# A change to a kernel

A Trainium2 kernel in raw Bass. Each change is traced through the code before it is run; then its result is given, and at the end why.

## The inputs

From the reference program:

~~~python
D_MODEL = 1024
BATCH = 1
SEQ = 1024
DEPTH = 1
N_META = 16
CHUNK = 128
Q_BLOCK = 128
PAD = CHUNK - N_META
D_SSD = 2 * D_MODEL
SSD_HEAD_DIM = 64
H_SSD = D_SSD // SSD_HEAD_DIM
SSD_GROUPS = 4
D_STATE = 128
CONV_K = 4
CONV_DIM = D_SSD + 2 * SSD_GROUPS * D_STATE
H_ATT = 16
ATT_HEAD_DIM = 64
D_ATT = H_ATT * ATT_HEAD_DIM
N_COLS = D_SSD + CONV_DIM + H_SSD + D_ATT + 3 * D_ATT + H_ATT + 2 * D_MODEL
EPS = 1e-6
PLE_DIM = 256
HEAD_DIM = 64
DIFF_HEADS = 4
DIFF_QK = 2 * HEAD_DIM
DIFF_V = 2 * HEAD_DIM
DIFF_WIDTH = DIFF_HEADS * DIFF_V
DIL_HEADS = 8
DIL_WIDTH = DIL_HEADS * HEAD_DIM
DIL_PATTERNS = ((128, 1), (512, 4), (2048, 16))
MIX_WIDTH = DIFF_WIDTH + DIL_WIDTH
NORM_EPS = 1e-6
MASK_VALUE = -1e30
IN_SPLIT_SIZES = (
    DIFF_HEADS * DIFF_QK,
    DIFF_HEADS * DIFF_QK,
    DIFF_WIDTH,
    DIL_WIDTH,
    DIL_WIDTH,
    DIL_WIDTH,
    MIX_WIDTH,
)
IN_WIDTH = sum(IN_SPLIT_SIZES)
_drawn_inputs = setup_inputs
def setup_inputs(seed=0):
    out = dict(first_inputs(seed))
    for name, value in second_inputs(seed + 1).items():
        if name != "x":
            out[name + "_2"] = value
    return out
def setup_inputs(seed=0):
    import zlib
    import numpy as np
    out = dict(_drawn_inputs(seed))
    spreads = {}
    factors = {'mix_norm_g_2': 6.635,
     'diff_q_norm_g_2': 8.0,
     'diff_k_norm_g_2': 8.0,
     'lambda_q1_2': 6.07,
     'lambda_k1_2': 4.399,
     'lambda_k2_2': 3.909,
     'diff_sub_norm_g_2': 8.0,
     'dil_q_norm_g_2': 8.0,
     'dil_k_norm_g_2': 8.0,
     'ple_norm_g_2': 8.0}
    for name, (base, spread) in spreads.items():
        noise = np.random.default_rng([zlib.crc32(name.encode()), seed]).standard_normal(out[name].shape)
        drawn = base * np.exp(spread * noise) if base else spread * noise
        out[name] = __import__('jax').numpy.asarray(drawn.astype(out[name].dtype))
    for name, factor in factors.items():
        out[name] = (out[name] * factor).astype(out[name].dtype)
    return out
~~~

## The kernel

This version passes the check below. Parts that the changes do not touch are left out, as marked.

~~~python
import concourse.bass as bass
from concourse import mybir
from contextlib import ExitStack
import math
F32 = mybir.dt.float32
F32R = mybir.dt.float32r
BF16 = mybir.dt.bfloat16
ALU = mybir.AluOpType
ACT = mybir.ActivationFunctionType
P = 128
D = 1024
T = 1024
META = 16
L = META + T
KT = D // P
# ... lines 16 to 22 left out
EARLY = 4
HALVES = [(META, META + 512), (META + 512, L)]
# ... lines 25 to 55 left out
def gemm_k(nc, out, w_hi, w_lo, a_hi, a_lo, k, kk=KT, first=True, final=True):
    nc.tensor.matmul(out, w_hi[:, k], a_hi, start=(k == 0 and first), stop=False)
    nc.tensor.matmul(out, w_hi[:, k], a_lo, start=False, stop=False)
    return nc.tensor.matmul(out, w_lo[:, k], a_hi, start=False, stop=(k == kk - 1 and final))
def gemm(nc, out, w_hi, w_lo, a_hi, a_lo, kk=KT):
    for k in range(kk):
        last = gemm_k(nc, out, w_hi, w_lo, a_hi(k), a_lo(k), k, kk)
    return last
# ... lines 64 to 66 left out
class Weights:
    def __init__(self, nc, ctx, src):
        self.nc, self.src, self.base = nc, src, -2
        self.raw = ctx.enter_context(nc.sbuf_tensor("w_raw", [P, 2, KT, P], F32))
        self.hi = ctx.enter_context(nc.sbuf_tensor("w_hi", [P, 2, KT, P], F32R))
        self.lo = ctx.enter_context(nc.sbuf_tensor("w_lo", [P, 2, KT, P], F32R))
# ... lines 73 to 78 left out
        self.used = s("used")
# ... lines 80 to 87 left out
    def split(self, eng, i, per, n):
        m = i * per + (self.base + n + 2)
        r = n % 2
        eng.wait_ge(self.loaded[r], i * (8 * per) + 8 * (self.base + n - r + 2) + 16)
        eng.wait_ge(self.used, m + 1)
        eng.sem_inc(self.turns, 1)
        self.nc.gpsimd.tensor_scalar(self.hi[:, r], self.raw[:, r], 1.0, 1.0, ALU.mult, ALU.mult).then_inc(self.hi_done, 1)
        eng.wait_ge(self.hi_done, m + 1)
        self.nc.gpsimd.tensor_tensor(self.lo[:, r], self.raw[:, r], self.hi[:, r].bitcast(F32),
                                     ALU.subtract).then_inc(self.ready, 1)
        eng.wait_ge(self.ready, m + 1)
        eng.sem_inc(self.raw_free, 1)
    def wait(self, eng, i, per, n):
        eng.wait_ge(self.ready, i * per + (self.base + n + 1))
# ... lines 102 to 104 left out
def lead_phase(nc, K, xT, gain, u_hi, u_lo):
    NCH = CH + 1
    with ExitStack() as ctx:
        sb = lambda n, sh, dt=F32: ctx.enter_context(nc.sbuf_tensor("x_" + n, sh, dt))
# ... lines 109 to 114 left out
        turned, copied, squared, rooted, inverted, diag_ok, spread, scaled, hi_ok, lo_ok = (s(n) for n in
            ["turned", "copied", "squared", "rooted", "inverted", "diag", "spread", "scaled", "hi", "lo"])
        block = ctx.enter_context(nc.Block())
        ps = K.psum
# ... lines 119 to 187 left out
        def _(dve):
            def low(c):
                dve.wait_ge(hi_ok, c + 1)
                nc.vector.tensor_tensor(u_lo[:, :, cols_of(c)], un[:, c % 2, :, 0:size(c)], u_hi[:, :, cols_of(c)].bitcast(F32),
                                        ALU.subtract).then_inc(lo_ok, 1)
# ... lines 193 to 221 left out
def ssd_phase(nc, K, u_hi, u_lo, sm):
    NCH, NP = CH + 1, 6 * 3
    with ExitStack() as ctx:
        sb = lambda n, sh, dt=F32: ctx.enter_context(nc.sbuf_tensor(n, sh, dt))
        W = K.W
# ... lines 227 to 229 left out
        raw = sb("conv_in", [P, 2, 3 + L])
# ... lines 231 to 249 left out
        u_ok, sq_ok, norm_sum, rooted, yf_ok, stored = s("u"), s("sq"), s("normsum"), s("rooted"), s("yf"), s("stored")
# ... lines 251 to 268 left out
        fill_mm, fill_ok, fill_st = s("gate_mm"), s("gate_copied"), s("gate_stored")
        nc_ok, eh_ok, el_ok, acs_out, st = d("nc"), d("ech_hi"), d("ech_lo"), d("acs_out"), d("stored")
        block = ctx.enter_context(nc.Block())
        ps = K.psum
        bank = lambda n, w=512: ps[:, 512 * n:512 * n + w]
# ... lines 274 to 280 left out
        def _(sp):
# ... lines 282 to 285 left out
            sp.sem_inc(stored, 16)
            for g in range(GROUPS):
                for n in range(10):
                    W.load(sp, g, 10, n)
                    if g == 0 and n == 5:
                        sp.wait_ge(back_ok, 2)
                        sp.dma_start(K.s["acs"], rows[0:SSD_H, META:L]).then_inc(acs_out, 16)
# ... lines 293 to 297 left out
                        sp.wait_ge(el_ok, 1)
                        sp.dma_start(K.s["ech"][:, 1], el[F]).then_inc(st, 16)
# ... lines 300 to 306 stand in the diff
            nc.gpsimd.tensor_copy(whi[:, :, :], wraw).then_inc(w_hi, 1)
            pool.wait_ge(w_hi, 1)
            nc.gpsimd.tensor_tensor(wlo[:, :, :], wraw, whi[:, :, :].bitcast(F32), ALU.subtract).then_inc(w_split, 1)
            W.split(pool, 0, 0, -1)
            for g in range(GROUPS):
                for n in range(6):
                    W.split(pool, g, 10, n)
                if g == 0:
                    pool.wait_ge(sm_ok, 1)
                for c in range(8):
# ... lines 317 to 319 left out
                        pool.wait_ge(st_ok, g * 8 + c - 1)
                    nc.gpsimd.tensor_tensor(heads(xst[0:Lc, c % 2]), heads(xdt[0:Lc, c % 2]),
                                            sm[0:Lc, g, 2, c].unsqueeze(2).to_broadcast([Lc, HG, 64]), ALU.mult).then_inc(xst_ok, 1)
                    if c % 2 == 1:
                        W.split(pool, g, 10, 6 + c // 2)
            for i in range(EARLY):
                W.split(pool, GROUPS - 1, 10, 10 + i)
        @block.tensor
        def _(pe):
            def project(g, t):
                W.wait(pe, g, 10, t)
                for j, (a, b) in enumerate(THIRDS):
                    if (g, t) == (0, 0) and j < 2:
                        pe.sem_inc(proj_ok, 1)
# ... lines 334 to 338 left out
                    gemm(nc, bank(3 * (t % 2) + j, b - a), W.hi[:, t % 2], W.lo[:, t % 2],
                         lambda k: u_hi[:, k, a:b], lambda k: u_lo[:, k, a:b]).then_inc(proj_ok, 1)
# ... lines 341 to 349 stand in the diff
                for j, (a, b) in enumerate(THIRDS):
                    gemm(nc, ps[0:SM, 512 * (3 + j):512 * (3 + j) + b - a], whi, wlo,
                         lambda k: u_hi[:, k, a:b], lambda k: u_lo[:, k, a:b]).then_inc(rows_mm, 1)
# ... lines 353 to 371 left out
                    last = nc.tensor.transpose(ps[0:SM, o:o + n], B["raw"][0:n, c, :], K.ident[0:n, 0:n])
                last.then_inc(back_mm, 1)
            def one(g, more):
# ... lines 375 to 458 left out
                else:
                    early_gate(0)
                for f in range(4):
                    pe.wait_ge(sq_ok, g * 4 + f + 1)
                    for h in range(2):
                        last = nc.tensor.matmul(bank(7 - h), K.ones[:, :], sq[:, f % 2, 512 * h:512 * (h + 1)],
# ... lines 465 to 471 stand in the diff
        @block.scalar
        def _(act):
            act.sem_inc(rooted, 2)
            act.sem_inc(raw_ok, 3)
            sums_src = K.s["acs"].rearrange("(g r) (c l) -> g c r l", r=HG, l=P)
            def load_sums(g, d):
                src = sums_src[g:g + 1, d - 1] if isinstance(g, int) else sums_src[bass.ds(g, 1), d - 1]
                act.dma_start(sums[:, d % 2], src.to_broadcast([P, HG, P])).then_inc(sums_in[d % 2], 16)
            def take(g, t):
                act.wait_ge(conv_ok, g * 6 + t + 1)
                for j, (a, b) in enumerate(THIRDS):
                    act.wait_ge(proj_ok, g * NP + 3 * t + j + 1)
                    if j == 2:
                        act.sem_inc(W.used, 1)
                    src = bank(6 + j if (g, t) == (0, 0) and j < 2 else 3 * (t % 2) + j, b - a)
                    nc.scalar.activation(raw[:, t % 2, 3 + a:3 + b], src, ACT.Copy).then_inc(raw_ok, 1)
            def one(g, more):
# ... lines 489 to 557 left out
                for f in range(4):
# ... lines 559 to 563 left out
                    nc.scalar.activation(sq[:, f % 2], feats[:, f, META:L], ACT.Square).then_inc(sq_ok, 1)
                def early_gate(i):
                    for h in range(2):
# ... lines 567 to 573 stand in the diff
                    early_gate(0)
                act.wait_ge(norm_sum, g * 4 + 4)
# ... lines 576 to 578 left out
                if not more:
                    early_gate(1)
# ... lines 581 to 589 stand in the diff
            act.wait_ge(K.kept, 16 * KT)
            for j, (a, b) in enumerate(THIRDS):
                act.wait_ge(rows_mm, j + 1)
                nc.scalar.activation(rows[:, a:b], ps[0:SM, 512 * (3 + j):512 * (3 + j) + b - a], ACT.Copy).then_inc(rows_ok, 1)
            groups(act, one)
        @block.vector
        def _(dve):
            dve.sem_inc(conv_ok, 2)
            nc.vector.memset(raw[:, :, 0:3], 0.0).then_inc(par_in, 16)
# ... lines 599 to 654 left out
            for g in range(GROUPS):
# ... lines 656 to 750 left out
                for f in range(4):
                    dve.wait_ge(zsilu, g * 4 + f + 1)
                    tt(feats[:, f, META:L], feats[:, f, META:L], z[:, f], ALU.mult).then_inc(u_ok, 1)
                dve.wait_ge(rooted, g * 2 + 4)
                ch.link(nc.vector.reciprocal(rms[:, :], rms[:, :]))
                dve.wait_ge(sq_ok, g * 4 + 4)
                for f in range(4):
# ... lines 758 to 774 stand in the diff
        out = K.s["pssd"].rearrange("f p (h c) -> h f p c", h=2)
        @block.sync
        def _(sp):
# ... lines 778 to 783 stand in the diff
        def _(pool):
            for h in range(2):
                for n in range(NY):
# ... lines 787 to 792 stand in the diff
                    for p in range(2):
                        W.wait(pe, h, NY, 2 * f + p)
                        for k in range(KT):
                            if f == 0:
                                pe.wait_ge(lo_ok, h * NY + 8 * p + k + 1)
                            last = gemm_k(nc, ps[:, 512 * (f % 4):512 * (f % 4 + 1)], W.hi[:, p], W.lo[:, p],
# ... lines 799 to 801 left out
        def _(act):
            act.sem_inc(copied, 4)
            def fetch(h, q):
                if h == 1:
                    act.wait_ge(lo_ok, 4 * q + 4)
                act.dma_start(yraw[:, 4 * q:4 * q + 4], y_src[h, q]).then_inc(y_in[q], 16)
            def split(h, k):
                act.wait_ge(y_in[k // 4], 16 * h + 16)
                nc.scalar.activation(y_hi[:, k], yraw[:, k], ACT.Copy).then_inc(hi_ok, 1)
            def release(n):
                act.wait_ge(done, n + 1)
                act.sem_inc(W.used, 1)
            def finish(h, f):
                release(16 * h + 2 * f + 1)
                if h == 1 or f >= 2:
                    act.wait_ge(stored[f % 2], h * 64 + 16 * (f // 2))
# ... lines 818 to 826 stand in the diff
            for f in range(7):
                release(2 * f)
                finish(0, f)
            release(14)
            for k in range(8):
                split(1, k)
            finish(0, 7)
            for k in range(8, NY):
                split(1, k)
# ... lines 836 to 839 left out
        def _(dve):
            for k in range(2 * NY):
                dve.wait_ge(hi_ok, k + 1)
                nc.vector.tensor_tensor(y_lo[:, k % NY], yraw[:, k % NY], y_hi[:, k % NY].bitcast(F32), ALU.subtract).then_inc(lo_ok, 1)
def pieces_of(n):
    return [(a, min(a + 512, n)) for a in range(0, n, 512)]
def run_passes(eng, n, one):
    with eng.Fori(0, n // 2 - 1) as i:
        one(i * 2, 0, True)
# ... lines 849 to 855 stand in the diff
    first = lambda h, kb: max(512 * h, P * kb - META)
    rows = lambda h, kb: META if kb == 4 + 4 * h else P
# ... lines 858 to 867 left out
    G1, Q0, G2, Q1, K0, K1, K2, Z0, Z1, V0, V1, V2, G0 = range(13)
# ... lines 869 to 872 left out
    starts, ends, lows = (Q0, K0, Z0, V0), (Q1, K2, Z1, V2), [Q0, Q1, K0, K1, K2]
# ... lines 874 to 883 left out
    with ExitStack() as ctx:
        sb = lambda n, sh, dt=F32: ctx.enter_context(nc.sbuf_tensor(n, sh, dt))
# ... lines 886 to 899 stand in the diff
        max_mm, max_ok, rows_ok = s("max_mm"), s("max_read"), s("rows")
        proj_mm, proj_act, proj_low = s("proj_mm"), s("proj_act"), s("proj_low")
# ... lines 902 to 904 left out
        z_ok, den_ok, num_ok, y_ok = s("z"), s("den"), s("num"), s("y")
        stored = [s("stored0"), s("stored1")]
        carried, cleared = s("carried"), s("cleared")
        block = ctx.enter_context(nc.Block())
# ... lines 909 to 914 stand in the diff
        nc_src = K.s["nc"].rearrange("(g j) l -> g j l", j=2)
        row_src = K.s["ech"].rearrange("(g j) a l -> g j a l", j=2)
        y_dst = K.s["yatt"]
        @block.sync
        def _(sp):
            def lines(g, r):
                for j in range(2):
                    src = nc_src[g, j:j + 1] if isinstance(g, int) else nc_src[bass.ds(g, 1), j]
                    sp.dma_start(ncb[:, j], src.to_broadcast([P, L])).then_inc(nc_in, 16)
# ... lines 924 to 928 left out
            sp.wait_ge(const_ok, 1)
# ... lines 930 to 939 left out
            for i in range(PAIRS // 2 - 1):
                section(i, 0)
# ... lines 942 to 948 stand in the diff
                for n in range(4):
                    W.split(pool, h, 4, n)
        def passes(one):
            for i in range(PAIRS // 2 - 1):
                one(i * 2, 0, True, True)
                one(i * 2 + 1, 1, True, True)
            one(PAIRS - 2, 0, True, False)
            one(PAIRS - 1, 1, False, False)
        @block.tensor
        def _(pe):
            def part(p, r, u, k, more=True):
                a, b = cols[u]
                n = 4 * p + 3 + tile[u] if more else 4 * p + 3
                if isinstance(p, int) and p < 0 and u in lows:
# ... lines 963 to 972 stand in the diff
            def free_bank(p, u, more=True):
                if more and u - 2 in lows:
                    pe.wait_ge(proj_low, p * 5 + 5 + lows.index(u - 2) + 1)
                else:
                    least(pe, proj_act, index(p, u, more) - 1)
            def turn_values(p, r, u, more=True):
                g = (G0, G1, G2).index(u)
                free_bank(p, u, more)
                bank = bank_of(place(r, u, more), 512)
# ... lines 982 to 985 left out
            def scores(p, r, x):
                h, kb = units[x]
                n, q0, e = rows(h, kb), first(h, kb), 512 * h + 512
                if x == 0:
                    pe.wait_ge(proj_low, p * 5 + 5)
# ... lines 991 to 1088 left out
            pe.sem_inc(pv_ok, NU)
            for u in lows:
                for k in range(KT):
                    part(-1, 1, u, k)
                if u == Q0:
                    pe.wait_ge(proj_mm, 1)
                    pe.sem_inc(proj_mm, 1)
            pe.wait_ge(const_ok, 1)
            pe.wait_ge(proj_mm, 6)
            pe.sem_inc(proj_mm, 2)
# ... lines 1099 to 1108 left out
            passes(one)
        @block.scalar
# ... lines 1111 to 1117 stand in the diff
                if u in (G0, G1, G2):
                    g = (G0, G1, G2).index(u)
# ... lines 1120 to 1122 left out
                    for j in range(2):
                        last = nc.scalar.activation(V[0:rs, 4 * g:4 * g + m, j], src[:, :, j], ACT.Copy)
# ... lines 1125 to 1130 left out
                nc.scalar.activation(dst, bank(b - a), ACT.Copy).then_inc(proj_act, 1)
# ... lines 1132 to 1143 left out
            def copy_out(p, h):
                act.wait_ge(pv_ok, p * NU + (5 if h == 0 else 14) + NU)
                act.wait_ge(y_ok, p * 2 + h + 2)
                nc.scalar.activation(num[:, :], ps[:, OB:OB + 512], ACT.Copy).then_inc(o_ok, 1)
            def copy_sums(p, h):
                act.wait_ge(sum_ok, p * 2 + h + 3)
                act.wait_ge(y_ok, p * 2 + h + 2)
                nc.scalar.activation(den[:, :], ps[:, OB + 512:OB + 1024], ACT.Copy).then_inc(d_ok, 1)
            def store(p, h):
                act.wait_ge(y_ok, p * 2 + h + 3)
                dst = y_dst[bass.ds(p, 1), :, 512 * h:512 * h + 512].rearrange("a p t -> (a p) t")
                act.dma_start(dst, yt[:, h]).then_inc(stored[h], 16)
            def step(p, r, x, more):
# ... lines 1157 to 1170 left out
                if x == 9:
                    act.wait_ge(proj_act, index(p, Z1, more) + 1)
                    nc.scalar.activation(zT[:, :], zT[:, :], ACT.Silu).then_inc(z_ok, 1)
# ... lines 1174 to 1178 left out
                if x == 12:
                    store(p, 0)
# ... lines 1181 to 1194 stand in the diff
            act.sem_inc(o_ok, 1)
            act.sem_inc(d_ok, 2)
            for u in lows:
                empty(-1, 1, u)
                if u == Q0:
                    act.wait_ge(proj_act, 1)
                    act.sem_inc(proj_act, 1)
            act.wait_ge(proj_low, 5)
            act.sem_inc(proj_act, 2)
# ... lines 1204 to 1211 left out
        def _(dve):
            def low(p, r, u):
                a, b = cols[u]
# ... lines 1215 to 1221 stand in the diff
                    chained = opens[i] != (x, a)
                    if chained:
                        dve.wait_ge(max_ok, g * NI + x + 1)
                    dve.sem_inc(carried, 1)
                    for j in range(2):
                        m = mn[:, i, 64 * j:64 * j + 1]
# ... lines 1228 to 1242 left out
            def invert(p, h):
                dve.wait_ge(o_ok, p * 2 + h + 2)
                dve.wait_ge(d_ok, p * 2 + h + 3)
                nc.vector.reciprocal(den[:, :], den[:, :]).then_inc(den_ok, 1)
            def finish(p, h):
                dve.wait_ge(den_ok, p * 2 + h + 1)
                nc.vector.tensor_tensor(num[:, :], num[:, :], den[:, :], ALU.mult).then_inc(num_ok, 1)
                dve.wait_ge(num_ok, p * 2 + h + 1)
                dve.wait_ge(z_ok, p + 1)
                dve.wait_ge(stored[h], p * 16 + 16)
                nc.vector.tensor_tensor(yt[:, h], num[:, :], zT[:, 512 * h:512 * h + 512], ALU.mult).then_inc(y_ok, 1)
            def step(p, r, x, more):
# ... lines 1255 to 1258 left out
                if x == 7:
                    invert(p, 0)
                if x == 10:
                    finish(p, 0)
                accumulate(p, x)
                for u, k in share_of(x, more):
                    if k == KT - 1 and u in lows:
                        low(p, r, u)
            def one(p, r, more, after):
# ... lines 1268 to 1275 stand in the diff
                invert(p, 1)
                step(p + 1, 1 - r, 2, after)
                finish(p, 1)
                step(p + 1, 1 - r, 3, after)
            one.eng = dve
            dve.sem_inc(max_ok, 1)
            dve.sem_inc(y_ok, 2)
            dve.sem_inc(acc_ok, NU)
            dve.sem_inc(sum_ok, 1)
            for r in range(2):
                dve.sem_inc(stored[r], 16)
            nc.vector.memset(ek[:, :, :].bitcast(F32), 0.0)
            nc.vector.memset(mn[:, :, :], 0.0).then_inc(cleared, 1)
# ... lines 1289 to 1305 stand in the diff
        raw = sb("m_raw", [P, 4, T])
        y_hi, y_lo = sb("m_yhi", [P, KT, T], F32R), sb("m_ylo", [P, KT, T], F32R)
        pssd = sb("m_pssd", [P, 2, T])
        sg, sa = sb("m_sg", [P, T]), sb("m_sa", [P, T])
        bias = sb("m_bias", [P, 2 * KT])
        s = lambda n: semaphore(nc, ctx, "m_" + n)
# ... lines 1312 to 1318 stand in the diff
        block = ctx.enter_context(nc.Block())
        ps = K.psum
        def store(act, f):
            act.wait_ge(m_ok, f + 1)
            act.dma_start(K.s["merged"][f], pssd[:, f % 2]).then_inc(stored[f % 2], 16)
            if f + 2 < KT:
                act.wait_ge(stored[f % 2], 16 * (f // 2 + 1))
                act.dma_start(pssd[:, f % 2], K.s["pssd"][f + 2]).then_inc(p_in[f % 2], 16)
        @block.sync
        def _(sp):
            sp.dma_start(bias[:, :], K.d["gate_bias"]).then_inc(b_in, 16)
# ... lines 1330 to 1335 stand in the diff
            for n in range(3 * KT - EARLY):
                W.split(pool, 0, 0, n)
        @block.tensor
        def _(pe):
            for f in range(KT):
                for n in range(3) if f < FULL else [2]:
                    t = 3 * f + n if f < FULL else 3 * FULL + f - FULL
                    W.wait(pe, 0, 0, t)
                    if n < 2:
                        pe.wait_ge(sig_ok, 4 * f + 2 * n + 2)
                    else:
# ... lines 1347 to 1349 left out
                        if f == 0:
                            pe.wait_ge(lo_ok, KT)
                    wl, wh = W.lo[:, t % 2], W.hi[:, t % 2]
                    for h in range(2):
                        if n < 2:
                            act_hi = lambda k: u_hi[:, k, META + 512 * h:META + 512 * (h + 1)]
                            act_lo = lambda k: u_lo[:, k, META + 512 * h:META + 512 * (h + 1)]
# ... lines 1357 to 1359 left out
                        o = (1024 * n if n < 2 else out_bank(f)) + 512 * h
                        gemm(nc, ps[:, o:o + 512], wh, wl, act_hi, act_lo).then_inc(unit, 1)
# ... lines 1362 to 1377 stand in the diff
                    for h in range(2):
                        if f < FULL:
                            act.wait_ge(unit, 6 * f + 2 * n + h + 1)
                            if h == 1:
                                act.sem_inc(W.used, 1)
                        else:
                            act.wait_ge(early_in, 16)
                        if f >= 1:
                            act.wait_ge(g1_ok if n == 0 else g2_ok, 2 * f if n == 0 else 2 * f + 2)
                        src = ps[:, 1024 * n + 512 * h:1024 * n + 512 * (h + 1)] if f < FULL else early[:, 2 * (f - FULL) + n, 512 * h:512 * (h + 1)]
                        nc.scalar.activation((sa if n else sg)[:, 512 * h:512 * (h + 1)], src, ACT.Sigmoid, bias=bias[:, KT * n + f:KT * n + f + 1]).then_inc(sig_ok, 1)
                if f >= 1:
                    store(act, f - 1)
                act.wait_ge(unit, units_to(f + 1))
                act.sem_inc(W.used, 1)
            store(act, KT - 1)
            for f in (KT - 2, KT - 1):
                act.wait_ge(stored[f % 2], 64)
# ... lines 1396 to 1402 stand in the diff
                dve.wait_ge(p_in[f % 2], 16 * (f // 2 + 1))
                p = pssd[:, f % 2]
# ... lines 1405 to 1418 left out
                dve.sem_inc(m_ok, 1)
def post_phase(nc, K, a_hi, a_lo, o1, x1, row_of):
# ... lines 1421 to 1426 left out
    with ExitStack() as ctx:
        sb = lambda n, sh, dt=F32: ctx.enter_context(nc.sbuf_tensor("o_" + n, sh, dt))
        W = K.W
        raw, o0, x0 = sb("raw", [P, KT, 512]), sb("first", [P, KT, 512]), sb("x", [P, KT, 512])
# ... lines 1431 to 1435 left out
        hi_ok, lo_ok, unit, copied, squared, summed = (s(n) for n in ["hi", "lo", "unit", "copied", "squared", "summed"])
# ... lines 1437 to 1439 left out
        ps = K.psum
        bank = lambda n: ps[:, 512 * n:512 * n + 512]
# ... lines 1442 to 1531 left out
        def _(dve):
            tt = nc.vector.tensor_tensor
            def low(h, k):
                dve.wait_ge(hi_ok, KT * h + k + 1)
                at = (slice(None), k, slice(512 * h, 512 * h + 512))
                tt(a_lo[at], raw[:, k], a_hi[at].bitcast(F32), ALU.subtract).then_inc(lo_ok, 1)
            def invert(n):
                dve.wait_ge(rooted, n + 1)
                nc.vector.reciprocal(rs[:, :], rs[:, :]).then_inc(inverted, 1)
                dve.wait_ge(inverted, n + 1)
            def split(k):
                dve.wait_ge(h_hi, k + 1)
                tt(a_lo[:, k, FIRST], un[:, k % 2], a_hi[:, k, FIRST].bitcast(F32), ALU.subtract).then_inc(h_lo, 1)
# ... lines 1545 to 1572 left out
def mixers_phase(nc, K, u_hi, u_lo, strips, pt, S, o1, x1, row_of):
# ... lines 1574 to 1578 left out
    place = lambda q, g: order(q).index(g)
# ... lines 1580 to 1627 left out
    with ExitStack() as ctx:
        sb = lambda n, sh, dt=F32: ctx.enter_context(nc.sbuf_tensor("a_" + n, sh, dt))
        W = K.W
# ... lines 1631 to 1633 left out
        vT, zT = sb("vT", [P, 2, 512]), sb("zT", [P, 3, 512])
        sq, un = sb("sq", [P, 2, 512]), sb("un", [P, 2, 512])
        mn, eq, ek = sb("maxrows", [P, 2, 4, P]), sb("queryrows", [P, 2, 512], F32R), sb("keyrows", [P, P], F32R)
        num, den = sb("num", [P, 512]), sb("den", [P, 512])
# ... lines 1638 to 1641 left out
        const_ok, cleared, par_in, strip_in = s("const"), s("cleared"), s("par_in"), [s("strip_in0"), s("strip_in1")]
        gfull, gfree, sfull, sfree = s("proj_full"), s("proj_free"), s("small_full"), s("small_free")
        sq_ok, rs_ok, rs_c, un_ok, hi_ok, lo_ok = s("squared"), s("rs"), s("rs_chain"), s("scaled"), s("hi"), s("lo")
# ... lines 1645 to 1649 left out
        stored = [s(f"stored{i}") for i in range(3)]
# ... lines 1651 to 1653 left out
        ps = K.psum
        ST, MX, OB, GB = 0, 1024, 2048, 3072
        gbank = lambda n: ps[:, GB + 512 * (n % 2):GB + 512 * (n % 2) + 512]
        acc = lambda h: acc0[:, :, :] if h == 0 else S[:, 1].rearrange("p (j c) -> p j c", j=2)
# ... lines 1658 to 1673 left out
        def _(sp):
# ... lines 1675 to 1684 left out
            def store(p, h):
                n = 2 * p + h
                sp.wait_ge(y_ok, n + 1)
                sp.dma_start(K.s["mix"][p][:, 512 * h:512 * h + 512], zT[:, n % 3]).then_inc(stored[n % 3], 16)
# ... lines 1689 to 1720 left out
        def _(pool):
            def split_rows(q, g):
                c = number_of(q, g)
                if g in (GK0, GK1):
                    at = slice(512 * g, 512 * g + 512)
                    hi, lo = k_hi[:, q % 2, at], k_lo[:, q % 2, at]
                    least(pool, st_ok, 16 * (q - 1))
                else:
                    n = 2 * q + g - GQ0
                    hi, lo = q_hi[:, n % 3], q_lo[:, n % 3]
# ... lines 1731 to 1749 left out
        def _(pe):
# ... lines 1751 to 1844 left out
            for p in range(-1, PASSES):
                q = p + 1
                for x in range(U):
                    X = nexts(p, x)
                    gemms = share(q, x) if q < PASSES else []
                    late = [it for it in smalls(p, x) if is_late(p, x, it)]
# ... lines 1851 to 1876 left out
        def _(act):
# ... lines 1878 to 1953 left out
            def copy_out(p, h):
                n = 2 * p + h
                act.wait_ge(pv_ok, 8 * n + 8)
                least(act, y_ok, n)
                o = ps[:, OB + 512 * h:OB + 512 * h + 512]
                if diff(p):
                    nc.scalar.activation(den[:, :], o, ACT.Square)
                nc.scalar.activation(num[:, :], o, ACT.Copy).then_inc(o_ok, 1)
            def gates(q):
# ... lines 1963 to 1991 left out
            for p in range(-1, PASSES):
                q = p + 1
                for x in range(U):
# ... lines 1995 to 2003 left out
                    late = [it for it in smalls(p, x) if is_late(p, x, it)]
# ... lines 2005 to 2027 left out
        def _(dve):
# ... lines 2029 to 2107 left out
            def invert(p, h, part):
                dve.wait_ge(sfree, number[("D", p, h)] + 1)
                c = slice(256 * part, 256 * part + 256)
                nc.vector.reciprocal(den[:, c], den[:, c]).then_inc(inv_ok, 1)
# ... lines 2112 to 2117 left out
            def finish(p, h):
                n = 2 * p + h
                m = n % 3
                if diff(p):
                    dve.wait_ge(den_c, n + 1)
                    stt(num[:, :], num[:, :], K.outgain[:, 0:1], den[:, :], ALU.mult, ALU.mult).then_inc(num_ok, 1)
                else:
                    dve.wait_ge(inv_ok, 2 * (n - 2 * DIFF) + 2)
                    tt(num[:, :], num[:, :], den[:, :], ALU.mult).then_inc(num_ok, 1)
                dve.wait_ge(num_ok, n + 1)
                dve.wait_ge(z_ok, n + 1)
                tt(zT[:, m], num[:, :], zT[:, m], ALU.mult).then_inc(y_ok, 1)
# ... lines 2130 to 2190 left out
def tail_phase(nc, K, xr):
# ... lines 2192 to 2194 left out
    with ExitStack() as ctx:
        sb = lambda n, sh, dt=F32: ctx.enter_context(nc.sbuf_tensor("t_" + n, sh, dt))
        W = K.W
        a_hi, a_lo = sb("hi", [P, KT, T], F32R), sb("lo", [P, KT, T], F32R)
        raw = sb("raw", [P, KT, 512])
# ... lines 2200 to 2206 left out
        hi_ok, lo_ok, unit, added, squared, summed = (s(n) for n in ["hi", "lo", "unit", "added", "squared", "summed"])
        rooted, inverted, scaled, r_hi, r_lo = (s(n) for n in ["rooted", "inverted", "scaled", "r_hi", "r_lo"])
        pturn, p_hi_ok, p_lo_ok, w_hi_ok, w_lo_ok = (s(n) for n in ["pturn", "p_hi", "p_lo", "pw_hi", "pw_lo"])
        gate_mm, ple_mm, sig_ok, prod_ok, sum_ok, turned, copied = (s(n) for n in
            ["gate_mm", "ple_mm", "sig", "prod", "sum", "turned", "copied"])
        stored = [s(f"stored{i}") for i in range(4)]
        block = ctx.enter_context(nc.Block())
        ps = K.psum
        GAIN = K.gains[:, 3 * KT:4 * KT]
        bank = lambda n: ps[:, 512 * n:512 * n + 512]
# ... lines 2217 to 2220 left out
        def _(sp):
# ... lines 2222 to 2227 left out
            def store(v):
                sp.wait_ge(copied, v + 1)
                sp.dma_start(out[v % KT, v // KT], raw[:, v % 4].rearrange("p (c n) -> p c n", n=P)).then_inc(stored[v % 4], 16)
# ... lines 2231 to 2360 left out
        def _(dve):
            tt = nc.vector.tensor_tensor
            def low(h, k):
                dve.wait_ge(hi_ok, KT * h + k + 1)
                at = (slice(None), k, slice(512 * h, 512 * h + 512))
                tt(a_lo[at], raw[:, k], a_hi[at].bitcast(F32), ALU.subtract).then_inc(lo_ok, 1)
            def invert(h):
                dve.wait_ge(rooted, h + 1)
                nc.vector.reciprocal(rs[:, :], rs[:, :]).then_inc(inverted, 1)
                dve.wait_ge(inverted, h + 1)
# ... lines 2371 to 2406 left out
def program(nc, d, s):
    K = Kernel(d, s)
    with ExitStack() as top:
        sb = lambda n, sh, dt=F32: top.enter_context(nc.sbuf_tensor(n, sh, dt))
        K.psum = top.enter_context(nc.psum_tensor("psum", [P, 4096], F32))
        K.ident, K.tri, K.ones = sb("ident", [P, P]), sb("tri", [P, P]), sb("ones", [P, P])
        K.eps = sb("eps", [P, 1])
        K.pairs = sb("pairs", [P, P])
        K.neglam, K.outgain = sb("neglam", [P, 1]), sb("outgain", [P, 1])
        K.gains = sb("gains", [P, 4 * KT])
        K.W = Weights(nc, top, K.d["w_all"])
        K.kept = top.enter_context(nc.semaphore("xT_kept"))
        with ExitStack() as one:
            sb1 = lambda n, sh, dt=F32: one.enter_context(nc.sbuf_tensor(n, sh, dt))
            K.halfid, K.maskq, K.maskk = (sb1(n, [P, 2, P], BF16) for n in ("halfid", "maskq", "maskk"))
            u_hi, u_lo = sb1("u_hi", [P, KT, L], F32R), sb1("u_lo", [P, KT, L], F32R)
            with ExitStack() as c0:
                sm = c0.enter_context(nc.sbuf_tensor("ssd_small", [P, GROUPS, 4, CH + 1, HG], F32))
                with ExitStack() as c1:
                    xT = c1.enter_context(nc.sbuf_tensor("xT", [P, KT, L], F32))
                    lead_phase(nc, K, xT, K.gains[:, 0:KT], u_hi, u_lo)
                    clear_semaphores(nc)
                K.W.base = 0
# ... lines 2430 to 2442 stand in the diff
            SPAN = 2 * T - P
            W = K.W
            W.base = W.base + 3 * KT - EARLY
# ... lines 2446 to 2468 left out
def kernel(**inputs):
# ... lines 2470 to 2538 left out
    s["gates"] = nc.dram_tensor("s_gates", (EARLY, P, T), F32, kind="Internal").ap()
# ... lines 2540 to 2545 left out
~~~

## The check

Each version is built for the chip and then run in the instruction-level simulator with its race detector on. The run must end, and the outputs must be finite and agree with the reference within bounds. A version can fail by a data race, a semaphore race, a deadlock, NaN or inf, wrong values, a read of memory that it has not written, or a refusal by the build. The simulator fills memory that was never written with NaN and refuses most reads of bytes that still belong to an earlier tile.

## Change 1, to the kernel above

~~~diff
--- before.py
+++ after.py
@@ -300,7 +300,7 @@
             for i in range(EARLY):
                 W.load(sp, GROUPS - 1, 10, 10 + i)
             sp.wait_ge(stored, 64 * GROUPS + 16)
-            sp.wait_ge(fill_st, 16 * EARLY)
+            sp.wait_ge(fill_st, 16 * (EARLY - 2))
         @block.gpsimd
         def _(pool):
             pool.wait_ge(w_in, 48)
@@ -341,9 +341,7 @@
             def early_gate(i):
                 W.wait(pe, GROUPS - 1, 10, 10 + i)
                 for h, (a, b) in enumerate(HALVES):
-                    if i == 3:
-                        pe.wait_ge(fill_ok, h + 1)
-                    gemm(nc, bank(2 * (i % 3) + h), W.hi[:, i % 2], W.lo[:, i % 2],
+                    gemm(nc, bank(2 * i + h), W.hi[:, i % 2], W.lo[:, i % 2],
                          lambda k: u_hi[:, k, a:b], lambda k: u_lo[:, k, a:b]).then_inc(fill_mm, 1)
             def project_rows():
                 pe.wait_ge(w_split, 1)
@@ -465,7 +463,7 @@
                                                 start=(f == 0), stop=(f == 3))
                     last.then_inc(norm_sum, 1)
                 if not more:
-                    for i in range(1, EARLY):
+                    for i in range(1, EARLY - 1):
                         early_gate(i)
             project(0, 0)
             groups(pe, one)
@@ -567,7 +565,7 @@
                         act.wait_ge(fill_mm, 2 * i + h + 1)
                         if h == 1:
                             act.sem_inc(W.used, 1)
-                        nc.scalar.activation(z[:, i, 512 * h:512 * h + 512], bank(2 * (i % 3) + h), ACT.Copy).then_inc(fill_ok, 1)
+                        nc.scalar.activation(z[:, i, 512 * h:512 * h + 512], bank(2 * i + h), ACT.Copy).then_inc(fill_ok, 1)
                     act.wait_ge(fill_ok, 2 * i + 2)
                     act.dma_start(K.s["gates"][i], z[:, i]).then_inc(fill_st, 16)
                 if not more:
@@ -581,9 +579,6 @@
                 for f in range(4):
                     act.wait_ge(yf_ok, g * 4 + f + 1)
                     act.dma_start(y_dst[g, f], feats[:, f, META:L]).then_inc(stored, 16)
-                if not more:
-                    early_gate(2)
-                    early_gate(3)
             act.wait_ge(w_in, 48)
             nc.scalar.activation(aneg, arow, ACT.Exp).then_inc(aexp, 1)
             take(0, 0)
@@ -758,17 +753,19 @@
                     stt(feats[:, f, META:L], feats[:, f, META:L], par[:, g, 34 + f:35 + f], rms[:, :], ALU.mult, ALU.mult).then_inc(yf_ok, 1)
                 dve.wait_ge(yf_ok, g * 4 + 4)
                 assert ch.n == ch.per, ch.n
-def ssd_out_phase(nc, K):
+def ssd_out_phase(nc, K, u_hi, u_lo):
     NY = 16
     with ExitStack() as ctx:
         sb = lambda n, sh, dt=F32: ctx.enter_context(nc.sbuf_tensor(n, sh, dt))
         W = K.W
         yraw = sb("yo_raw", [P, NY, 512])
         y_hi, y_lo = sb("yo_hi", [P, NY, 512], F32R), sb("yo_lo", [P, NY, 512], F32R)
-        res = sb("yo_out", [P, 2, 512])
+        res, late = sb("yo_out", [P, 2, 512]), sb("yo_gates", [P, 2, T])
         s = lambda n: semaphore(nc, ctx, "so_" + n)
         y_in = [s(f"yin{q}") for q in range(4)]
         hi_ok, lo_ok, done, copied, stored = s("hi"), s("lo"), s("done"), s("copied"), [s("stored0"), s("stored1")]
+        gate_mm, gate_ok, gate_st = s("gate_mm"), s("gate_copied"), s("gate_stored")
+        gate_bank = lambda i, h: ps[:, 2048 + 1024 * i + 512 * h:2048 + 1024 * i + 512 * h + 512]
         block = ctx.enter_context(nc.Block())
         ps = K.psum
         y_src = K.s["y"].rearrange("(q t) p (h c) -> h q p t c", h=2, q=4)
@@ -778,6 +775,7 @@
             for h in range(2):
                 for k in range(NY):
                     W.load(sp, h, NY, k)
+            sp.wait_ge(gate_st, 32)
             for r in range(2):
                 sp.wait_ge(stored[r], 16 * 8)
         @block.gpsimd
@@ -787,6 +785,9 @@
                     W.split(pool, h, NY, n)
         @block.tensor
         def _(pe):
+            W.wait(pe, 0, NY, -1)
+            for h, (a, b) in enumerate(HALVES):
+                gemm(nc, gate_bank(1, h), W.hi[:, 1], W.lo[:, 1], lambda k: u_hi[:, k, a:b], lambda k: u_lo[:, k, a:b]).then_inc(gate_mm, 1)
             for h in range(2):
                 for f in range(8):
                     pe.wait_ge(copied, h * 8 + f + 1)
@@ -818,9 +819,23 @@
                 nc.scalar.activation(res[:, f % 2], ps[:, 512 * (f % 4):512 * (f % 4 + 1)], ACT.Copy).then_inc(copied, 1)
                 act.wait_ge(copied, h * 8 + f + 5)
                 act.dma_start(out[h, f], res[:, f % 2]).then_inc(stored[f % 2], 16)
+            def late_gate(i):
+                for j in range(2):
+                    if i == 1:
+                        act.wait_ge(gate_mm, j + 1)
+                        if j == 1:
+                            act.sem_inc(W.used, 1)
+                    nc.scalar.activation(late[:, i, 512 * j:512 * j + 512], gate_bank(i, j), ACT.Copy).then_inc(gate_ok, 1)
+                act.wait_ge(gate_ok, 2 * i + 2)
+                act.dma_start(K.s["gates"][EARLY - 2 + i], late[:, i]).then_inc(gate_st, 16)
+            act.sem_inc(W.used, 1)
             for q in range(4):
                 fetch(0, q)
-            for k in range(NY):
+            late_gate(0)
+            for k in range(8):
+                split(0, k)
+            late_gate(1)
+            for k in range(8, NY):
                 split(0, k)
             for q in range(4):
                 fetch(1, q)
@@ -849,7 +864,7 @@
         one(i * 2 + 1, 1, True)
     one(n - 2, 0, True)
     one(n - 1, 1, False)
-def fox_phase(nc, K, u_hi, u_lo):
+def fox_phase(nc, K, u_hi, u_lo, fm):
     PAIRS = ATT_H // 2
     units = [(0, kb) for kb in range(5)] + [(1, kb) for kb in range(9)]
     NU = len(units)
@@ -886,14 +901,14 @@
         W = K.W
         q_hi, q_lo = sb("f_qhi", [P, 2, T], F32R), sb("f_qlo", [P, 2, T], F32R)
         k_hi, k_lo = sb("f_khi", [P, 2, L], F32R), sb("f_klo", [P, 2, L], F32R)
-        vT, zT = sb("f_vT", [P, L]), sb("f_zT", [P, T])
+        vT, zT = sb("f_vT", [P, L]), fm[:, 0]
         V, acc = sb("f_v", [P, CH + 1, 2, 64]), sb("f_sum", [P, 2, 2, 512])
         ncb = sb("f_decay", [P, 2, L])
         ek, eq = sb("f_keyrows", [P, 2, L], F32R), sb("f_queryrows", [P, T], F32R)
         mn = sb("f_max", [P, CH, P])
         junk = sb("f_junk", [P, 2, 512])
         pt = sb("f_exp", [P, 2, 2, 512])
-        num, den = sb("f_num", [P, 512]), sb("f_den", [P, 512])
+        num, den = fm[:, 1, 0:512], fm[:, 1, 512:T]
         yt = sb("f_y", [P, 2, 512])
         s = lambda n: semaphore(nc, ctx, "f_" + n)
         const_ok, nc_in, ek_in = s("const"), s("decay_in"), [s("rows_in0"), s("rows_in1")]
@@ -909,6 +924,7 @@
         ps = K.psum
         ST, MX, OB, FB = 0, 1024, 2048, 3072
         bank_of = lambda n, w: ps[:, FB + 512 * (n % 2):FB + 512 * (n % 2) + w]
+        u_bank = lambda p, r, u, more, w: ps[:, ST:ST + w] if isinstance(p, int) and (p, u) == (-1, Q0) else bank_of(place(r, u, more), w)
         place = lambda r, u, more=True: PRE - r + turn_of(u, more)
         ahead = lambda p, x: isinstance(p, int) and p == PAIRS - 1 and x >= 5
         score_bank = lambda p, x: MX if ahead(p, x) and x % 2 == 1 else ST
@@ -942,7 +958,7 @@
                 section(i, 1)
             section(PAIRS // 2 - 1, 0)
             for r in range(2):
-                sp.wait_ge(stored[r], 16 * PAIRS + 16)
+                sp.wait_ge(stored[r], 16 * PAIRS + 16 - 16 * r)
         @block.gpsimd
         def _(pool):
             for h in range(PAIRS):
@@ -963,10 +979,11 @@
                     n = tile[u]
                 w = n % 2 if isinstance(p, int) else (1 + (tile[u] if more else 0)) % 2
                 if k == 0:
-                    free_bank(p, u, more)
+                    if not (isinstance(p, int) and (p, u) == (-1, Q1)):
+                        free_bank(p, u, more)
                     if u in starts:
                         W.wait(pe, 0, 0, n)
-                last = gemm_k(nc, bank_of(place(r, u, more), b - a), W.hi[:, w], W.lo[:, w],
+                last = gemm_k(nc, u_bank(p, r, u, more, b - a), W.hi[:, w], W.lo[:, w],
                               u_hi[:, k, a:b], u_lo[:, k, a:b], k)
                 if k == KT - 1:
                     last.then_inc(proj_mm, 1)
@@ -1111,7 +1128,7 @@
         def _(act):
             def empty(p, r, u, more=True):
                 n = index(p, u, more)
-                bank = lambda w: bank_of(place(r, u, more), w)
+                bank = lambda w: u_bank(p, r, u, more, w)
                 act.wait_ge(proj_mm, n + 1)
                 if u in ends:
                     act.sem_inc(W.used, 1)
@@ -1181,14 +1198,12 @@
             def one(p, r, more, after):
                 for x in range(4, NU):
                     step(p, r, x, more)
-                copy_out(p, 1)
                 if more:
+                    copy_out(p, 1)
                     empty(p, r, G0)
                     for x in range(4):
                         step(p + 1, 1 - r, x, after)
-                else:
-                    copy_sums(p, 1)
-                store(p, 1)
+                    store(p, 1)
             one.eng = act
             act.sem_inc(exp_ok, 1)
             act.sem_inc(rows_ok, 1)
@@ -1215,7 +1230,7 @@
                 dve.wait_ge(proj_act, index(p, u) + 1)
                 hi, lo = ((q_hi, q_lo) if tile[u] == 0 else (k_hi, k_lo))
                 c = slice(a - META, b - META) if tile[u] == 0 else slice(a, b)
-                nc.vector.tensor_tensor(lo[:, 1 - r, c], bank_of(place(r, u), b - a), hi[:, 1 - r, c].bitcast(F32), ALU.subtract).then_inc(proj_low, 1)
+                nc.vector.tensor_tensor(lo[:, 1 - r, c], u_bank(p, r, u, True, b - a), hi[:, 1 - r, c].bitcast(F32), ALU.subtract).then_inc(proj_low, 1)
             def maxima(g, x):
                 dve.wait_ge(max_mm, g * NM + SLOT[x] + 1)
                 for i, a, e, o in pieces[x]:
@@ -1268,8 +1283,6 @@
                 for x in range(4, NU):
                     step(p, r, x, more)
                 if not more:
-                    invert(p, 1)
-                    finish(p, 1)
                     return
                 step(p + 1, 1 - r, 0, after)
                 step(p + 1, 1 - r, 1, after)
@@ -1289,17 +1302,19 @@
             dve.wait_ge(cleared, 1)
             for j in range(2):
                 nc.vector.memset(ek[64 * j:64 * j + 1, :, :].bitcast(F32), 1.0)
-                nc.vector.memset(mn[:, :, 64 * j + 1:64 * j + 3], 1.0)
-            nc.vector.memset(acc[:, :, :, :], 0.0).then_inc(const_ok, 1)
-            dve.wait_ge(const_ok, 1)
-            for u in lows:
+                last = nc.vector.memset(mn[:, :, 64 * j + 1:64 * j + 3], 1.0)
+            last.then_inc(const_ok, 1)
+            low(-1, 1, Q0)
+            nc.vector.memset(acc[:, :, :, :], 0.0).then_inc(cleared, 1)
+            dve.wait_ge(cleared, 2)
+            for u in lows[1:]:
                 low(-1, 1, u)
             for x in range(8):
                 maxima(0, x)
             for x in range(4):
                 step(0, 0, x, True)
             passes(one)
-def merge_phase(nc, K, u_hi, u_lo):
+def merge_phase(nc, K, u_hi, u_lo, fm):
     with ExitStack() as ctx:
         sb = lambda n, sh, dt=F32: ctx.enter_context(nc.sbuf_tensor(n, sh, dt))
         W = K.W
@@ -1312,7 +1327,9 @@
         y_in, hi_ok, lo_ok, p_in = [s(f"yin{k}") for k in range(4)], s("hi"), s("lo"), [s("pin0"), s("pin1")]
         b_in, unit, sig_ok, g1_ok, g2_ok, gm, m_ok = s("bin"), s("unit"), s("sig"), s("g1"), s("g2"), s("gm"), s("m")
         stored = [s("stored0"), s("stored1")]
-        early, early_in = sb("m_early", [P, EARLY, T]), s("early_in")
+        early, early_in = fm, s("early_in")
+        zT, num, den = fm[:, 0, 512:T], fm[:, 1, 0:512], fm[:, 1, 512:T]
+        taken, last_ok = s("taken"), s("last_pair")
         FULL = KT - EARLY // 2
         units_to = lambda f: 6 * min(f, FULL) + 2 * max(f - FULL, 0)
         out_bank = lambda f: 0 if f == KT - 1 else 2048
@@ -1330,6 +1347,7 @@
             for n in range(3 * KT - EARLY):
                 W.load(sp, 0, 0, n)
                 if n == 4:
+                    sp.wait_ge(last_ok, 3)
                     sp.dma_start(early[:, :, :], K.s["gates"].rearrange("i p t -> p i t")).then_inc(early_in, 16)
         @block.gpsimd
         def _(pool):
@@ -1362,16 +1380,21 @@
         @block.scalar
         def _(act):
             act.sem_inc(sig_ok, 4)
+            nc.scalar.activation(den, ps[:, 2560:3072], ACT.Copy).then_inc(taken, 1)
+            nc.scalar.activation(num, ps[:, 2048:2560], ACT.Copy).then_inc(taken, 1)
             for k in range(4):
                 act.dma_start(raw[:, k], K.s["yatt"][k]).then_inc(y_in[k], 16)
             for k in range(2):
                 act.dma_start(pssd[:, k], K.s["pssd"][k]).then_inc(p_in[k], 16)
             for k in range(KT):
                 act.wait_ge(y_in[k % 4], 16 * (k // 4 + 1))
+                if k == KT - 1:
+                    act.wait_ge(last_ok, 3)
                 nc.scalar.activation(y_hi[:, k], raw[:, k % 4], ACT.Copy).then_inc(hi_ok, 1)
                 if 1 <= k <= 4:
                     act.wait_ge(lo_ok, k)
-                    act.dma_start(raw[:, k - 1], K.s["yatt"][k + 3]).then_inc(y_in[k - 1], 16)
+                    n = 512 if k == 4 else T
+                    act.dma_start(raw[:, k - 1, 0:n], K.s["yatt"][k + 3][:, 0:n]).then_inc(y_in[k - 1], 16)
             act.wait_ge(b_in, 16)
             for f in range(KT):
                 for n in range(2):
@@ -1396,7 +1419,15 @@
         @block.vector
         def _(dve):
             dve.sem_inc(g2_ok, 2)
+            dve.wait_ge(taken, 2)
+            nc.vector.reciprocal(den, den).then_inc(last_ok, 1)
+            dve.wait_ge(last_ok, 1)
+            nc.vector.tensor_tensor(num, num, den, ALU.mult).then_inc(last_ok, 1)
             for k in range(KT):
+                if k == 4:
+                    dve.wait_ge(lo_ok, 4)
+                    dve.wait_ge(last_ok, 2)
+                    nc.vector.tensor_tensor(raw[:, 3, 512:T], num, zT, ALU.mult).then_inc(last_ok, 1)
                 dve.wait_ge(hi_ok, k + 1)
                 nc.vector.tensor_tensor(y_lo[:, k], raw[:, k % 4], y_hi[:, k].bitcast(F32), ALU.subtract).then_inc(lo_ok, 1)
             for f in range(KT):
@@ -2430,13 +2461,14 @@
                 ssd_phase(nc, K, u_hi, u_lo, sm)
                 clear_semaphores(nc)
             K.W.base = 10 * GROUPS + EARLY
-            ssd_out_phase(nc, K)
+            ssd_out_phase(nc, K, u_hi, u_lo)
             clear_semaphores(nc)
             K.W.base = K.W.base + 32
-            fox_phase(nc, K, u_hi, u_lo)
+            fm = sb1("fox_last", [P, EARLY, T])
+            fox_phase(nc, K, u_hi, u_lo, fm)
             clear_semaphores(nc)
             K.W.base = K.W.base + 4 * KT
-            merge_phase(nc, K, u_hi, u_lo)
+            merge_phase(nc, K, u_hi, u_lo, fm)
             clear_semaphores(nc)
         with ExitStack() as two:
             sb2 = lambda n, sh, dt=F32: two.enter_context(nc.sbuf_tensor(n, sh, dt))
~~~

### Trace

1. Hunks in order.
 - `ssd_phase` sync: the last `fill_st` wait drops from 64 to 32.
 - PE `early_gate`: banks `2*i+h`, and the `fill_ok` wait for i == 3 is gone. The trip list becomes i = 1, 2 (with i = 0 earlier).
 - Scalar: the same bank formula; `early_gate(2)` and `early_gate(3)` are removed, with their `W.used` increments.
 - `ssd_out_phase`: takes `u_hi, u_lo`; new buffer `late` (8192 bytes), new semaphores `gate_mm`, `gate_ok`, `gate_st`, and banks 4 to 7. PE computes gate 3; the scalar engine copies gates 2 and 3 and adds two `W.used` increments.
 - `fox_phase`: `zT`, `num`, `den` move to `fm`. `u_bank` puts the first Q0 at bank 0, and the wait for the first Q1 is skipped. The last pair's tail is removed, the `stored[1]` total is lowered, and the memsets are reordered.
 - `merge_phase`: `early` becomes `fm`, and the last pair's second half is finished there through `taken` and `last_ok`.
 - `program`: allocates `fm` and passes it on.

2. Tile numbering in `Weights`. `wait` asks for `ready >= i*per + base + n + 1`, so a PE call with n reads tile number i*per+base+n, counted from 0. `split` has `m = i * per + (self.base + n + 2)` and leaves `ready` at m+1, so `split(n)` makes tile m, two ahead of the PE's tile n. In ssd (base 0), the PE's gate i reads tile 30+10+i: gates 0, 1, 2, 3 are tiles 40, 41, 42, 43. The pool's last four calls, `W.split(pool, GROUPS - 1, 10, 10 + i)`, make tiles 42, 43, 44, 45. Tiles 44 and 45 are the first two of `ssd_out_phase`, whose base is 44.

3. Starting value of `used`. Tile m goes into slot m%2, which held tile m-2. `eng.wait_ge(self.used, m + 1)` is exact if `used` starts at 2: after tiles 0..m-2 it holds 2+(m-1) = m+1. The initial increment lies in omitted lines, so it is tested. In group 0 the pool's n = 5 makes tile 7 and needs 8, which is 2 plus the six projections, 0..5. In the passing version the last split, m = 45, needs 46, and the uses are tiles 0..43, 44 in all; so the start is at least 2. A start of 4 would let tile m be written before tile m-2, or even m-3, was counted as read, so nothing would order the pool's overwrite of `hi`/`lo` against PE reads. Two it is.

4. Does the PE's new gate 2 start correctly in ssd? `early_gate(2)` waits for `ready` 43, which is tile 42. That split needs `used` 43: 2 plus tiles 0..40. The scalar `early_gate(0)` counts tile 40. Tile 43 needs 44, and the scalar `early_gate(1)` counts tile 41. So the pool finishes i = 0 and i = 1, and the PE writes gate 2 to `bank(4)` and `bank(5)`, the same banks that `2 * (i % 3) + h` gave before. `norm_sum` uses banks 7 and 6. No conflict there.

5. What of the pool's i = 2 and i = 3? The loop is still `for i in range(EARLY)` with EARLY = 4.
 - i = 2: m = 30+12+2 = 44, needing `used >= 45`.
 - i = 3: m = 45, needing `used >= 46`.
 - `used` in ssd after the change: 2, plus 40 for tiles 0..39 (four groups of ten), plus one each from scalar gates 0 and 1, makes 44.
 
 The removed scalar calls `early_gate(2)` and `early_gate(3)` held `if h == 1: act.sem_inc(W.used, 1)` and gave 45 and 46. Nothing added to ssd replaces them. The pool waits at 45 with the semaphore at 44.

6. Can the later increments rescue it? `act.sem_inc(W.used, 1)` now stands near the top of the `ssd_out_phase` scalar body, before `fetch(0, q)`, and the second one is in `late_gate(1)`. Reaching them requires the scalar engine to leave the ssd block while the pool is still inside it. Between the phases stand the block exit of ssd and `clear_semaphores(nc)`, so all engines have likely met first. The new code relies on that meeting too: `late_gate(0)` reads `gate_bank(0, j)`, bytes that the PE wrote in ssd, with no wait on `fill_mm`. The bodies of Block exit and of `clear_semaphores` are left out, but the phases share SBUF and reset semaphores only on that basis. So the increment is behind the meeting and the pool never arrives at it.

7. Does an existing phase already lean on a later phase's increments? In `fox_phase` the pool does 8*4 = 32 splits, tiles base+2..base+33, the last needing tile base+31, which is the last tile of that same phase. ssd before the change fits this too: 46 = 2+44. Each phase closes its own account; after the change ssd is two short. Were the start 3, m = 45 would still be short (45 against 46).

8. Sync side: loads for tiles further on depend on `raw_free` in omitted lines. The end wait `fill_st` 32 matches two scalar stores, so sync does not add to the fault.

9. Remaining places, ssd_out. Space: W 24576, u 66560, masks 1536, four constants 2048, gains and singles about 140, three 32768-byte buffers 98304, `res` 4096, `late` 8192, giving about 205452 against about 208 KiB. It fits. `gate_bank(1, h)` is banks 6 and 7; the main loop reaches banks 4..7 never, since it uses `512 * (f % 4)`. Gate 3 reads slot 1, tile 43, with `ready >= 44`: correct.

10. Remaining places, fox and merge. Merge holds `raw` 16384, `y_hi/y_lo` 65536, `pssd` 8192, `sg/sa` 8192, `bias` 64 and `fm` 16384 with the 94860 common bytes: 209612, and `fm` replaces an equal `early`, so it fits. The last pair's accumulators at 2048 and 2560 (OB) are copied at once by the scalar engine into `num` and `den`. `raw[:, 3, 512:T]` is written by the vector engine after `lo_ok` 4, and read after `last_ok` 3; the DMA for it covers only 0:512. The `early` load waits for `last_ok` 3, after `zT`, `num` and `den` are read. PE's first write to 2048 in merge waits `lo_ok` KT, after both copies. These close.

11. Weighing. Nothing in steps 9 and 10 fails, and those phases are later anyway. The certain fault on every schedule is step 5: the pool's `W.split` for tile 44 waits for `used` 45, while ssd now delivers 44. The forecast is a hang at the end of `ssd_phase`; the only reservation is the unseen form of the block exit and the initial count.

Verdict before the run: it deadlocks (chance of passing: 8 in 100).

### Result

The version deadlocked.

~~~text
DeadlockException: Deadlock detected!
simulate(): machine quiescent with 5 timeline(s) still parked — deadlock:
  Core 0: ACT waits for PL, PL waits for ACT.
  Core 0: ACT is stuck at I-7188 (EventSemaphore, just after kernel.py:581): barrier_Pool_Activation_PE_DVE_SP_release (Sem97) is 0 and must be >= 1. PL I-7197 (EventSemaphore, just before kernel.py:94) would add 4, but comes 11 instructions after I-1074, where PL is stuck; 8 more instructions would add to it.
  Core 0: PL is stuck at I-1074 (EventSemaphore, just before kernel.py:94): w_used (Sem106) is 44 and must be >= 45. ACT I-8428 (EventSemaphore, just before kernel.py:808) would add 1, but comes 3 instructions after I-7188, where ACT is stuck; 169 more instructions would add to it.
  Core 0: DVE is stuck at I-7192 (EventSemaphore, just before kernel.py:858): barrier_Pool_Activation_PE_DVE_SP_release (Sem97) is 0 and must be >= 1. PL I-7197 (EventSemaphore, just before kernel.py:94) would add 4, but comes 11 instructions after I-1074, where PL is stuck; 8 more instructions would add to it.
  Core 0: PE is stuck at I-7190 (EventSemaphore, just before kernel.py:57): barrier_Pool_Activation_PE_DVE_SP_release (Sem97) is 0 and must be >= 1. PL I-7197 (EventSemaphore, just before kernel.py:94) would add 4, but comes 11 instructions after I-1074, where PL is stuck; 8 more instructions would add to it.
  ... the rest is left out
~~~

## Trying a fix

Step 5 found this fault: PL parks at I-1074 with `w_used` at 44 against 45, for tile 44. ACT's I-8428 would supply the increment, but it follows I-7188, the barrier that PL must release. Tiles 44 and 45 belong in `ssd_out_phase`, since tile 45 overwrites gate 3's slot.

~~~diff
--- before.py
+++ after.py
@@ -298,5 +298,5 @@
                         sp.wait_ge(el_ok, 1)
                         sp.dma_start(K.s["ech"][:, 1], el[F]).then_inc(st, 16)
-            for i in range(EARLY):
+            for i in range(EARLY - 2):
                 W.load(sp, GROUPS - 1, 10, 10 + i)
             sp.wait_ge(stored, 64 * GROUPS + 16)
@@ -323,5 +323,5 @@
                     if c % 2 == 1:
                         W.split(pool, g, 10, 6 + c // 2)
-            for i in range(EARLY):
+            for i in range(EARLY - 2):
                 W.split(pool, GROUPS - 1, 10, 10 + i)
         @block.tensor
@@ -773,4 +773,6 @@
         @block.sync
         def _(sp):
+            for n in (-2, -1):
+                W.load(sp, 0, NY, n)
             for h in range(2):
                 for k in range(NY):
@@ -781,4 +783,6 @@
         @block.gpsimd
         def _(pool):
+            for n in (-2, -1):
+                W.split(pool, 0, NY, n)
             for h in range(2):
                 for n in range(NY):
~~~

Tile 43 needs 44, which ssd delivers. In `ssd_out_phase` the first `W.used` increment gives 45 for tile 44, and `late_gate(1)` gives 46 for tile 45 after gate 3 is computed. Moving loads with splits keeps their pairing. The body of `W.load` is left out; it likely numbers tiles as `split` does, so a negative n should serve. A second fault in fox or merge may have been hidden. No space is added. Chance of passing: 76 in 100.

The patched version passed the check.

The passing run confirms that the account of `W.used` closes once tiles 44 and 45 are split in `ssd_out_phase`; the patched version was not run on a chip. This cures the fault and keeps the change. Moving the two `W.load` calls as well is more order than the printed lines ask for: it puts both loads behind the barrier at the end of `ssd_phase`. That move rests on a guess at the left-out body of `W.load`, and no run tested its hunks alone.

## Why change 1 failed

The rule comes from the code and the message: an increment behind a barrier cannot meet a wait in front of it. Before the change, the scalar engine's increments for gates 2 and 3 stood in the same block as the pool's last splits, so no barrier lay between them.

A chip would hang as well, though this was not run: the Trainium skill's page on debugging hangs names unsatisfiable semaphore waits as a usual cause.

The trace in hindsight. The forecast before the run was right, and step 5 decided it. Step 3 inferred the start value of 2 from the printed waits, since the increment itself stands in left-out lines; the printed 44 confirms it, as 2 plus 42 uses. Step 6 rested on the unseen block exit; the message shows the barrier, with ACT, DVE and PE parked on its release. Both reservations of step 11 are settled. Step 10 names fox but works only merge, so the moved first Q0 bank and the skipped wait for Q1 went untraced. They still stand in the patched version, which passed the check.

To carry over. When work that increments a semaphore running across phases is moved past a phase barrier, recount every wait left before the barrier, prefetching splits on other engines included, against the increments that remain there.
